# First residual gate moved to DRAM-accumulated partial sums, indexer scores regrouped by query block, and stick-breaking suffix sums split into float32r halves

A Trainium2 kernel in Tile, reviewed for correctness before it was run.

## The reference

~~~python
import jax
import jax.numpy as jnp
from jax import lax
import numpy as np
D_MODEL = 2048
BATCH = 1
SEQ = 512
DEPTH = 1
HEAD_DIM = 128
SB_HEADS = 8
DSA_HEADS = 8
IDX_HEADS = 16
IDX_DIM = 64
TOPK_MAX = 256
D_FF = 5632
CONV_WIDTH = 3
Q_BLOCK = 128
ROPE_THETA = 10000.0
NORM_EPS = 1e-6
N_MOD = 6
SB_WIDTH = SB_HEADS * HEAD_DIM
DSA_WIDTH = DSA_HEADS * HEAD_DIM
IDX_Q_WIDTH = IDX_HEADS * IDX_DIM
IN_SPLIT_SIZES = (SB_WIDTH, SB_WIDTH, SB_WIDTH, DSA_WIDTH, DSA_WIDTH, DSA_WIDTH,
                  IDX_Q_WIDTH, IDX_DIM, IDX_HEADS, D_MODEL, D_MODEL)
IN_WIDTH = 3 * SB_WIDTH + 3 * DSA_WIDTH + IDX_Q_WIDTH + IDX_DIM + IDX_HEADS + 2 * D_MODEL
kernel_name = "hybrid_stickbreak_dsa_convffn_adaln"
def rmsnorm(x, g):
    xf = x.astype(jnp.float32)
    r = xf * lax.rsqrt(jnp.mean(xf * xf, axis=-1, keepdims=True) + NORM_EPS)
    return (r * g.astype(jnp.float32)).astype(x.dtype)
def rope(t, pos):
    d = t.shape[-1]
    inv_freq = 1.0 / (ROPE_THETA ** (jnp.arange(0, d, 2, dtype=jnp.float32) / d))
    ang = pos.astype(jnp.float32)[..., None] * inv_freq
    cos = jnp.cos(ang)[:, :, None, :]
    sin = jnp.sin(ang)[:, :, None, :]
    tf = t.astype(jnp.float32)
    t1, t2 = tf[..., : d // 2], tf[..., d // 2:]
    return jnp.concatenate([t1 * cos - t2 * sin, t2 * cos + t1 * sin], axis=-1).astype(t.dtype)
def stick_breaking_attention(q, k, v):
    B, S, H, dh = q.shape
    nb = S // Q_BLOCK
    scale = dh ** -0.5
    kpos = jnp.arange(S)
    qb = q.reshape(B, nb, Q_BLOCK, H, dh).transpose(1, 0, 2, 3, 4)
    def block(args):
        q_blk, start = args
        z = jnp.einsum('bqhd,bkhd->bhqk', q_blk, k,
                       preferred_element_type=jnp.float32) * scale
        qpos = start + jnp.arange(Q_BLOCK)
        past = (kpos[None, :] < qpos[:, None])[None, None]
        log1m = jnp.where(past, -jax.nn.softplus(z), 0.0)
        after = lax.cumsum(log1m, axis=3, reverse=True) - log1m
        w = jnp.where(past, jnp.exp(jax.nn.log_sigmoid(z) + after), 0.0)
        return jnp.einsum('bhqk,bkhd->bqhd', w.astype(v.dtype), v)
    starts = jnp.arange(nb, dtype=jnp.int32) * Q_BLOCK
    out = lax.map(block, (qb, starts))
    return out.transpose(1, 0, 2, 3, 4).reshape(B, S, H, dh)
def dsa_attention(q, k, v, qi, ki, wi):
    B, S, H, dh = q.shape
    nb = S // Q_BLOCK
    topk = min(TOPK_MAX, S // 4)
    kpos = jnp.arange(S)
    starts = jnp.arange(nb, dtype=jnp.int32) * Q_BLOCK
    def per_seq(args):
        q_s, k_s, v_s, qi_s, ki_s, wi_s = args
        q_blocks = q_s.reshape(nb, Q_BLOCK, H, dh)
        qi_blocks = qi_s.reshape(nb, Q_BLOCK, IDX_HEADS, IDX_DIM)
        wi_blocks = wi_s.reshape(nb, Q_BLOCK, IDX_HEADS)
        def block(bargs):
            q_b, qi_b, wi_b, start = bargs
            qpos = start + jnp.arange(Q_BLOCK)
            dots = jnp.einsum('qhi,ki->qhk', qi_b, ki_s,
                              preferred_element_type=jnp.float32) * (IDX_DIM ** -0.5)
            score = jnp.einsum('qh,qhk->qk', wi_b.astype(jnp.float32),
                               jax.nn.relu(dots)) * (IDX_HEADS ** -0.5)
            visible = kpos[None, :] <= qpos[:, None]
            score = jnp.where(visible, score, -jnp.inf)
            _, idx = lax.top_k(score, topk)
            k_sel = k_s[idx]
            v_sel = v_s[idx]
            logits = jnp.einsum('qhd,qkhd->qhk', q_b, k_sel,
                                preferred_element_type=jnp.float32) * (dh ** -0.5)
            valid = (idx <= qpos[:, None])[:, None, :]
            p = jax.nn.softmax(jnp.where(valid, logits, -jnp.inf), axis=-1)
            return jnp.einsum('qhk,qkhd->qhd', p.astype(v_s.dtype), v_sel)
        out = lax.map(block, (q_blocks, qi_blocks, wi_blocks, starts))
        return out.reshape(S, H, dh)
    return lax.map(per_seq, (q, k, v, qi, ki, wi))
def mixer(h, pos, w_in, w_a, w_b, w_o):
    B, S, _ = h.shape
    proj = h @ w_in
    offsets = [int(o) for o in np.cumsum(IN_SPLIT_SIZES)[:-1]]
    q_a, k_a, v_a, q_b, k_b, v_b, qi, ki, wi, g_a, g_b = jnp.split(proj, offsets, axis=-1)
    y_a = stick_breaking_attention(q_a.reshape(B, S, SB_HEADS, HEAD_DIM),
                                   k_a.reshape(B, S, SB_HEADS, HEAD_DIM),
                                   v_a.reshape(B, S, SB_HEADS, HEAD_DIM))
    y_a = y_a.reshape(B, S, SB_WIDTH) @ w_a
    y_b = dsa_attention(rope(q_b.reshape(B, S, DSA_HEADS, HEAD_DIM), pos),
                        rope(k_b.reshape(B, S, DSA_HEADS, HEAD_DIM), pos),
                        v_b.reshape(B, S, DSA_HEADS, HEAD_DIM),
                        rope(qi.reshape(B, S, IDX_HEADS, IDX_DIM), pos),
                        rope(ki[:, :, None, :], pos)[:, :, 0, :],
                        wi)
    y_b = y_b.reshape(B, S, DSA_WIDTH) @ w_b
    merged = jax.nn.sigmoid(g_a) * y_a + jax.nn.sigmoid(g_b) * y_b
    return merged @ w_o
def conv_ffn(h, w_up, conv_w, conv_b, w_down):
    u = h @ w_up
    S = u.shape[1]
    up = jnp.pad(u, ((0, 0), (CONV_WIDTH - 1, 0), (0, 0)))
    u = conv_b + sum(conv_w[i] * up[:, i:i + S] for i in range(CONV_WIDTH))
    a, b = jnp.split(u, 2, axis=-1)
    return (jax.nn.silu(a) * b) @ w_down
def setup_inputs(seed: int = 0) -> dict:
    key = jax.random.key(seed)
    ks = jax.random.split(key, 16)
    f32 = jnp.float32
    def nrm(k, shape, scale):
        return jax.random.normal(k, shape, f32) * scale
    x = nrm(ks[0], (BATCH, SEQ, D_MODEL), 1.0)
    c = nrm(ks[1], (BATCH, D_MODEL), 1.0)
    offset = jax.random.randint(ks[2], (BATCH, 1), 0, 4096, dtype=jnp.int32)
    positions = offset + jnp.arange(SEQ, dtype=jnp.int32)[None, :]
    w_in = nrm(ks[3], (DEPTH, D_MODEL, IN_WIDTH), D_MODEL ** -0.5)
    w_a = nrm(ks[4], (DEPTH, SB_WIDTH, D_MODEL), SB_WIDTH ** -0.5)
    w_b = nrm(ks[5], (DEPTH, DSA_WIDTH, D_MODEL), DSA_WIDTH ** -0.5)
    w_o = nrm(ks[6], (DEPTH, D_MODEL, D_MODEL), D_MODEL ** -0.5)
    w_ada = nrm(ks[7], (DEPTH, D_MODEL, N_MOD * D_MODEL), 0.1 * D_MODEL ** -0.5)
    b_ada = nrm(ks[8], (DEPTH, N_MOD * D_MODEL), 0.01)
    g_mix = 1.0 + nrm(ks[9], (DEPTH, D_MODEL), 0.02)
    g_ffn = 1.0 + nrm(ks[10], (DEPTH, D_MODEL), 0.02)
    w_up = nrm(ks[11], (DEPTH, D_MODEL, 2 * D_FF), D_MODEL ** -0.5)
    conv_w = nrm(ks[12], (DEPTH, CONV_WIDTH, 2 * D_FF), CONV_WIDTH ** -0.5)
    conv_b = nrm(ks[13], (DEPTH, 2 * D_FF), 0.01)
    w_down = nrm(ks[14], (DEPTH, D_FF, D_MODEL), D_FF ** -0.5)
    g_final = 1.0 + nrm(ks[15], (D_MODEL,), 0.02)
    return {"x": x, "c": c, "positions": positions, "w_in": w_in, "w_a": w_a, "w_b": w_b,
            "w_o": w_o, "w_ada": w_ada, "b_ada": b_ada, "g_mix": g_mix, "g_ffn": g_ffn,
            "w_up": w_up, "conv_w": conv_w, "conv_b": conv_b, "w_down": w_down,
            "g_final": g_final}
def reference(x, c, positions, w_in, w_a, w_b, w_o, w_ada, b_ada, g_mix, g_ffn,
              w_up, conv_w, conv_b, w_down, g_final):
    c_act = jax.nn.silu(c)
    for layer in range(DEPTH):
        mod = c_act @ w_ada[layer] + b_ada[layer]
        sh1, sc1, gt1, sh2, sc2, gt2 = jnp.split(mod[:, None, :], N_MOD, axis=-1)
        h = rmsnorm(x, g_mix[layer]) * (1 + sc1) + sh1
        x = x + (1 + gt1) * mixer(h, positions, w_in[layer], w_a[layer], w_b[layer], w_o[layer])
        h = rmsnorm(x, g_ffn[layer]) * (1 + sc2) + sh2
        x = x + (1 + gt2) * conv_ffn(h, w_up[layer], conv_w[layer], conv_b[layer], w_down[layer])
    return rmsnorm(x, g_final)
_drawn_inputs = setup_inputs
def setup_inputs(seed=0):
    import zlib
    import numpy as np
    out = dict(_drawn_inputs(seed))
    spreads = {}
    factors = {'b_ada': 3.272, 'g_mix': 3.894, 'g_ffn': 3.973, 'conv_b': 7.941, 'g_final': 2.749}
    for name, (base, spread) in spreads.items():
        noise = np.random.default_rng([zlib.crc32(name.encode()), seed]).standard_normal(out[name].shape)
        drawn = base * np.exp(spread * noise) if base else spread * noise
        out[name] = jnp.asarray(drawn.astype(out[name].dtype))
    for name, factor in factors.items():
        out[name] = (out[name] * factor).astype(out[name].dtype)
    return out
~~~

## The kernel before

This version passed the check below.

Parts that the change does not touch are left out, as marked.

~~~python
from contextlib import ExitStack, contextmanager
from fractions import Fraction
import numpy as np
import concourse.bass as bass
import concourse.tile as tile
from concourse import mybir
from concourse._compat import with_exitstack
F32 = mybir.dt.float32
F32R = mybir.dt.float32r
BF16 = mybir.dt.bfloat16
I32 = mybir.dt.int32
AF = mybir.ActivationFunctionType
ALU = mybir.AluOpType
PSUM = bass.MemoryType.PSUM
P = 128
D = 2048
S = 512
KT = D // P
HD = 128
NH = 8
IDXH = 16
IDXD = 64
TOPK = 128
NQB = S // P
FF = 5632
NJ = FF // P
HALF = S // 2
MID = 16
D0, D1, D2 = 6, 2, 4
AT = [0, D0, D0 + MID, D0 + MID + D1, D0 + 2 * MID + D1]
NQ = 8
NU = 3
LAG = 1
K_ORDER = list(range(1, KT, 2)) + list(range(0, KT, 2))
SLOTS = 62
EPS = 1e-6
NEG = -1.0e30
UNSEEN = -3.0e38
TAKEN = -3.3e38
INV_FREQ = [
# ... lines 41 to 51 left out
FREQ_ORDER = list(range(0, 64, 2)) + list(range(1, 64, 2))
# ... lines 53 to 63 left out
def block_kernel(ctx: ExitStack, tc: tile.TileContext, A: dict, out: bass.AP):
    nc = tc.nc
    sb = ctx.enter_context(tc.tile_pool(name="sb", bufs=1))
    pp = ctx.enter_context(tc.tile_pool(name="pp", bufs=1, space=PSUM))
    dr = ctx.enter_context(tc.tile_pool(name="dr", bufs=1, space=bass.MemoryType.DRAM))
# ... lines 69 to 72 left out
    def t2k(tag, bufs, dt=F32, w=S):
        return sb.tile([P, w], dt, tag=tag, bufs=bufs, name=nm(tag))
    def slot(dt=F32):
        return t2k("F", SLOTS, dt)
    def acc():
        return pp.tile([P, S], F32, tag="acc", bufs=3, name=nm("acc"))
    def att():
        return pp.tile([P, S], F32, tag="att", bufs=4, name=nm("att"))
    def outs():
        return pp.tile([P, S], F32, tag="outs", bufs=1, name=nm("outs"))
# ... lines 83 to 87 left out
    const = sb.tile([P, 5, P], F32, tag="const", name="const")
    ident, ones, negones, negtri, causal = (const[:, i, :] for i in range(5))
    vec = sb.tile([P, 96 + 2 * KT], F32, tag="vec", name="vec")
# ... lines 91 to 93 left out
    AT_H, AT_L = 16, 48
    def room(i, low):
        return sb.tile([P, 1024 + (AT_L if low else AT_H)], F32R, tag=f"w{'hl'[low]}{i}", name=f"w{'hl'[low]}{i}")
    def column(tag, w, bufs=1):
        return sb.tile([P, w], F32, tag=tag, bufs=bufs, name=nm(tag))
# ... lines 99 to 103 left out
    mask = [sb.tile([P, P], BF16, tag="mask0", name="mask0")]
# ... lines 105 to 109 left out
    mask.append(sb.tile([P, P], BF16, tag="mask1", name="mask1"))
# ... lines 111 to 134 left out
    def mm3(ps, lhs, rhs, first, last, check=True):
# ... lines 136 to 138 left out
        return mm(ps, al, bh, start=False, stop=last, skip_group_check=not check)
    def cols(w, k, n=P):
        return tuple(x[:, k * n : (k + 1) * n] for x in w)
    def proj(ps, chunks, rhs, per=8):
# ... lines 143 to 280 left out
    def behind(*pins):
        with ExitStack() as stack:
            for p in pins:
                stack.enter_context(tc.issue_after(p.ins))
            yield
    def ada_end(a, b):
        o = mod[:, a:b]
        if b - a == 1:
# ... lines 289 to 310 left out
    c_half = dr.tile([1, 1024], F32, tag="c_half", name="c_half")
# ... lines 312 to 314 left out
    def rms(squares, blocks=range(NQB), bank=outs):
# ... lines 316 to 321 left out
        r = sb.tile([P, NQB], F32, tag="r", bufs=2, name=nm("r"))
# ... lines 323 to 343 left out
    def ada_tile(k):
        last = [ada_half(cb, k, half) for half in range(2)][1]
        ada_end(k, k + 1)
        return last
    def evac(ps, rows=slice(0, P), scale=None):
        o = slot()
        act(o[rows], ps[rows], AF.Copy, **({} if scale is None else {"scale": scale}))
# ... lines 351 to 402 left out
    dram = lambda name, n, w=S: [dr.tile([P, w], F32, tag=f"{name}{i}", name=f"{name}{i}") for i in range(n)]
# ... lines 404 to 411 left out
    NATIVE = (2, 4, 6, 8, 10, 12, 14)
    LATE = slice(P, S)
# ... lines 414 to 419 left out
    for k in range(KT):
        with behind(*([last] if k in (1, 2) else [] if k else [last_ada])):
            modulate(xt[k], k, 0, xt[k])
        hi, lo = slot(F32R), slot(F32R)
        last = act(hi, xt[k], AF.Copy)
        raw = load(A["w_qi"][k]) if k in NATIVE else None
        if k == 0:
# ... lines 427 to 429 left out
        elif k == 1:
# ... lines 431 to 433 left out
            with behind(second_lo):
                ada_half(cb, k + 1, 1)
                ada_end(k + 1, k + 2)
            with behind(first_lo):
                w = prep(A["w_qi"][k])
        elif k == 2:
            with behind(second_lo):
                last_mod = ada_tile(k + 1)
            with behind(last_mod):
                tt(lo, xt[k], hi.bitcast(F32), ALU.subtract)
            w = None if raw is not None else prep(A["w_qi"][k])
        else:
            with behind(*([second_lo] if k == 3 else [])):
                last_ada = [ada_tile(k + 1)] if k + 1 < KT else []
            with behind(*last_ada):
# ... lines 449 to 452 left out
                else:
                    tt(lo, xt[k], hi.bitcast(F32), ALU.subtract)
            if k != 3 and raw is None:
                w = prep(A["w_qi"][k])
        h.append((hi, lo))
        if k == 0:
            act(v0, v0, AF.Copy, scale=r_col[:, :1])
            vs = [v0] + [evac(pv[i], scale=r_col[:, i % 4 : i % 4 + 1]) for i in range(1, 8)]
            qi_ps = [acc() for _ in range(3)] + [att() for _ in range(4)] + [outs()]
        if k >= 12:
            for i in range(2 * k - 24, 2 * k - 22):
                save(vd[i], vs[i])
        for j in range(NQ):
            if raw is not None:
                mm(qi_ps[j][:, LATE], raw[:, j * P : (j + 1) * P], xt[k][:, LATE], start=False, stop=k == KT - 1)
                continue
            mm3(qi_ps[j][:, LATE], cols(w, j), [t[:, LATE] for t in h[k]], k == 0, k == KT - 1)
    for j in range(NQ):
        o = slot()
        act(o[:, LATE], qi_ps[j][:, LATE], AF.Copy)
        save(qid[j][:, LATE], o[:, LATE])
    ada_left = [(t, half) for half in range(2) for t in range(32, 80)]
    cb[1] = None
    ada_ready = []
    def ada_load(n=1, tag=("raw", 8)):
        for _ in range(min(n, len(ada_left))):
            t, half = ada_left.pop(0)
            if half and cb[1] is None:
                cb[1] = t2k("raw", 8, w=1024)
                nc.sync.dma_start(cb[1], c_half.to_broadcast([P, 1024]))
            w = t2k(*tag, w=1024)
            nc.sync.dma_start(w, A["w_ada"][t * P : (t + 1) * P, half * 1024 : (half + 1) * 1024])
            ada_ready.append((w, t, half))
    def some_ada(n=1):
        for _ in range(n):
            if not ada_ready:
                ada_load()
            if ada_ready:
                w, t, half = ada_ready.pop(0)
                stt(w, w, 1.0, cb[half], ALU.mult, ALU.mult, accum_out=macc[:, t, half : half + 1])
    TN = IDXD + IDXH
    made = []
    for k in range(0, KT, 2):
        save(hd_[k // 2], xt[k])
    td_tail = dram("tail", 1)[0]
    ps = acc()
    for c in range(2):
        w = prep(A["w_tail"][c], 8 * TN)
        for k in range(8):
            last = mm3(ps[:TN], cols(w, k, TN), h[8 * c + k], c + k == 0, c + k == 8)
        for _ in range(2):
            forms_late(len(made))
            made.append(len(made))
    save(td_tail[:TN], evac(ps, slice(0, TN))[:TN])
    xd = dram("xd", 64)
    past = t2k("w", 2)[:, :P]
    nc.sync.dma_start(const[:, 2:], A["consts"][:, 2:5])
    nc.sync.dma_start(past, A["consts"][:, 5])
    nc.gpsimd.tensor_copy(mask[0], ident)
    nc.gpsimd.tensor_copy(mask[1], past)
    for j, (src, dst) in enumerate(((A["w_x0"][0], xd[0]), (A["w_x0"][1], xd[1]))):
        ps = (acc, att)[j % 2]()
        for c in range(2):
            w = prep(src[c])
            for k in range(8):
                i = 8 * c + k
                last = mm3(ps, cols(w, k), h[i], i == 0, i == KT - 1)
                if j == c == 1 and k == 0:
                    head = unit_head(A["w_x"][0], KT // 2 * P)
                if j == 1 and k % 2:
                    p = i // 2
                    f[p]["B21"], f[p]["B22"] = halves(h[i])
# ... lines 525 to 538 left out
    def rope_tables():
        f0, f1, f2, f3, f123, f23, fr = _turn_parts()
        inv = sb.tile([64, 1], F32, tag="inv", name="inv")
# ... lines 542 to 548 left out
        for half in range(2):
            at = slice(half * HALF, (half + 1) * HALF)
            q1, q2 = (t[:, at] for t in turn)
            tmp = sb.tile([P, 5 * HALF], F32, tag="soft", name=nm("soft"))[:64]
# ... lines 553 to 590 left out
        TWO_PI = float(np.nextafter(np.float32(2 * np.pi), np.float32(0)))
# ... lines 592 to 603 left out
    def shift_values():
        both = sb.tile([P, 1024], F32, tag="soft", name=nm("soft"))
# ... lines 606 to 640 left out
    def rope(src, dst, cosv, sinv, half, n=P):
        for _ in rope_steps(src, dst, cosv, sinv, half, n, t2k("ta", 2), t2k("sp", 2)):
            pass
    td_index = dram("index", 9)
    def index_ropes():
        tabs = [t2k("T", 2) for _ in range(2)]
        for i, t in enumerate(tabs):
            save(t, rope_d[1][:, i * S : (i + 1) * S])
        def get(j):
            r = t2k("w", 2)
            if j < 8:
                save(r[:, LATE], qid[j][:, LATE])
            else:
                save(r[:TN], td_tail[:TN])
            return r
        ahead = get(0)
        yield
        for j in range(9):
            r, ahead = ahead, get(j + 1) if j < 8 else None
            soft = sb.tile([P, 10 * P], F32, tag="soft", name=nm("soft"))
            tmp = soft[:, :S], soft[:, S : 2 * S]
            if j < 8:
                yield from rope_steps(r, [r], *tabs, 32, P, *tmp, LATE)
            else:
                yield from rope_steps(r, [r[:64], r[64:]], *tabs, 32, 64, *tmp)
            at = LATE if j < 8 else slice(0, S)
            save(td_index[j][:, at], r[:, at])
            yield
    def pause():
        soft_ada = soft_halves()
        for _ in range(3):
            next(soft_ada)
            yield
        while ada_soft:
            ada_end_soft()
    ada_soft = []
    def ada_end_soft():
        w, t, half = ada_soft.pop()
        stt(w, w, 1.0, cb[half], ALU.mult, ALU.mult, accum_out=macc[:, t, half : half + 1])
    def soft_halves():
        while True:
            if ada_soft:
                ada_end_soft()
            if ada_left and not ada_left[0][1] and u < 31:
                t, half = ada_left.pop(0)
                w = sb.tile([P, 1024], F32, tag="soft", name=nm("soft"))
                nc.sync.dma_start(w, A["w_ada"][t * P : (t + 1) * P, half * 1024 : (half + 1) * 1024])
                ada_soft.append((w, t, half))
            yield
    shift = shift_values()
    def beside():
        for task in (rope_tables(), pause(), index_ropes(), shift):
            yield from task
        yield from soft_halves()
    work = beside()
    for u in range(1, 32):
        def between(i, *pins):
            if not i:
                ada_load()
            with behind(*pins):
                next(work)
                if i:
                    some_ada()
        pair = unit(A["w_x"][u - 1], f, between, None, head if u == 1 else None)
        for i, o in enumerate(pair):
            if u >= 16:
                sig = act(o, o, AF.Sigmoid)
            save(xd[2 * u + i], o)
    for _ in shift:
        pass
    while ada_soft:
        ada_end_soft()
    def fetch(src, rows=slice(0, P)):
        t = slot()
        save(t[rows], src[rows])
        return t
    h = odd
    for k in range(0, KT, 2):
        r = t2k("w", 2)
        save(r, hd_[k // 2])
        h[k] = split(r)
    def values(g, vs):
        pv = [att() for _ in range(NQB)]
        w = prep(A["w_vb"][g, 0])
        for c in range(8):
            ahead = prep(A["w_vb"][g, c + 1]) if c < 7 else None
            for k in range(2):
                i = 2 * c + k
                for b in range(NQB):
                    mm3(pv[b], cols(h[K_ORDER[i]], b), cols(w, k, S), i == 0, i == KT - 1)
                    if b % 2:
                        yield
            w = ahead
        for b in range(NQB):
            vs.append(evac(pv[b]))
    def strips(a, b, c):
        return [b[:, 3 * P : 4 * P], c[:, : 2 * P], b[:, : 3 * P], a[:, : 4 * P]]
    def of_soft(soft):
        return soft[:, 6 * P :], soft[:, : 4 * P], soft[:, 4 * P : 6 * P]
    bias = [causal]
    def queries(j):
        t = slot()
        save(t[:, LATE], td_index[j][:, LATE])
        return t
    def indexer():
        kiR = split(fetch(td_index[8]))
        tail = fetch(td_tail, slice(0, TN))
        raw = [queries(j) for j in range(2)]
        yield
        wps = outs()
        for b in range(NQB):
            nc.tensor.transpose(wps[:, b * IDXH : (b + 1) * IDXH], tail[IDXD:TN, b * P : (b + 1) * P],
                                ident[IDXD:TN, IDXD:TN])
        wi = column("wi", NQB * IDXH).rearrange("p (b h) -> p b h", b=NQB)
        nc.vector.tensor_copy(wi.rearrange("p b h -> p (b h)"), wps[:, : NQB * IDXH])
        bias.extend(slot()[:, : (b + 1) * P] for b in range(1, NQB))
        yield
        def stacked(j, a):
            hi, lo = slice(a * IDXD, (a + 1) * IDXD), slice((1 - a) * IDXD, (2 - a) * IDXD)
            both = slot(F32R)
            act(both[hi, LATE], raw[j][hi, LATE], AF.Copy)
            tt(both[lo, LATE], raw[j][hi, LATE], both[hi, LATE].bitcast(F32), ALU.subtract)
            return both
        def score(j, a, both):
            for b in range(1, NQB):
                W, sc = (b + 1) * P, bias[b]
                dots = acc()
                for i in range(2):
                    mm(dots[:, :W], both[:, b * P : (b + 1) * P], kiR[i][:, :W], start=i == 0, stop=i == 1)
                r = t2k("w", 2)
                act(r[:, :W], dots[:, :W], AF.Relu, scale=IDXD**-0.5 * IDXH**-0.5)
                weight = wi[:, b, 2 * j + a : 2 * j + a + 1]
                if j + a == 0:
                    last = ts(sc, r[:, :W], weight, None, ALU.mult)
                else:
                    last = stt(sc, r[:, :W], weight, sc, ALU.mult, ALU.add)
            return last
        pair = [stacked(0, a) for a in range(2)]
        yield
        for j in range(8):
            if j + 2 < 8:
                raw.append(queries(j + 2))
            yield score(j, 0, pair[0])
            later = [stacked(j + 1, a) for a in range(2)] if j + 1 < 8 else None
            yield score(j, 1, pair[1])
            pair = later
        for b in range(1, NQB):
            sc = bias[b][:, b * P :]
            nc.gpsimd.affine_select(out=sc, in_=sc, pattern=[[-1, P]], compare_op=ALU.is_ge, fill=UNSEEN, base=0,
                                    channel_multiplier=1)
        for b in range(1, NQB):
            sc = bias[b]
            for i in range(TOPK // 8):
                m8 = sb.tile([P, 8], F32, tag="m8", bufs=2, name=nm("m8"))
                nc.vector.max(out=m8, in_=sc)
                nc.vector.match_replace(out=sc, in_to_replace=m8, in_values=sc, imm_value=TAKEN)
                if i % 2:
                    yield
            ts(sc, sc, TAKEN, NEG, ALU.not_equal, ALU.mult)
    def run(work, n=1):
        for _ in range(n):
            last = next(work, None)
        return last
    vb = [[], []]
    index = indexer()
    run(index)
    fill = values(0, vb[0])
    for i in range(16):
        run(fill, 2)
        last = run(index, 2 if i == 15 else 1)
        if i % 2:
            with behind(*([last] if last else [])):
                some_ada(len(ada_ready))
        else:
            ada_load()
    run(fill)
    with behind(sig):
        exp_ln = nc.scalar.preload_act_table_set("natural_log_exp_and_others").ins
    pairs = [[fetch(xd[2 * i]), fetch(xd[2 * i + 1])] for i in range(1)]
    def stick_1(hd):
        q, k = pairs[hd]
        act(q, q, AF.Copy, scale=HD**-0.5)
        zs = [acc() for _ in range(3)]
        z = strips(*zs)
        soft = sb.tile([P, 10 * P], F32, tag="soft", name=nm("soft"))
        for kb in (1, 3, 2, 0):
            q0 = kb * P
            zk = z[NQB - 1 - kb]
            mm(zk, k[:, q0 : q0 + P], q[:, q0:], start=kb != 3, stop=False, skip_group_check=True)
            mm(zk[:, :P], mask[0], mask[1], start=False, stop=True, skip_group_check=True)
        for n in (1, 2, 0):
            sp = of_soft(soft)[n]
            act(sp, zs[n][:, : sp.shape[1]], AF.Abs)
        with tc.issue_after(exp_ln):
            act(soft, soft, AF.Exp, scale=-1.0)
        act(soft, soft, AF.Ln, bias=1.0)
        return zs, soft
    def stick_2(zs, soft):
        for n in (1, 2, 0):
            sp = of_soft(soft)[n]
            last = stt(sp, zs[n][:, : sp.shape[1]], 0.0, sp, ALU.max, ALU.add)
        one, two, three, _ = strips(*of_soft(soft))
        later = t2k("T", 2)
        a, b = later[:, 2 * P : 3 * P], later[:, : 2 * P]
        tt(a, two[:, P:], one, ALU.add)
        tt(b[:, :P], three[:, P : 2 * P], two[:, :P], ALU.add)
        tt(b[:, P:], three[:, 2 * P :], a, ALU.add)
        return (a, b), last
    def stick_3(zs, soft, later):
        a, b = later
        one, two, three, four = strips(*of_soft(soft))
        z1, z2, z3, z4 = strips(*zs)
        for o, i, tri in (
            (z3, three, True), (z1, one, True), (z3[:, P : 2 * P], two[:, :P], False), (z3[:, 2 * P :], a, False),
            (z2, two, True), (z2[:, P:], one, False),
            (z4, four, True), (z4[:, P : 2 * P], three[:, :P], False), (z4[:, 2 * P :], b, False),
        ):
            mm(o, negtri if tri else negones, i, start=False, stop=True, skip_group_check=True)
        w = t2k("w", 2), t2k("w", 2), t2k("sp", 2)
        for n in (1, 2, 0):
            W = (S, S, 2 * P)[n]
            act(w[n][:, :W], zs[n][:, :W], AF.Exp)
        return strips(*w)
    def stick_4(hd, w, vs):
        o = outs()
        for i, kb in enumerate((3, 1, 2, 0)):
            mm(o[:, kb * P :], vs[kb][:, hd % 4 * HD : (hd % 4 + 1) * HD], w[NQB - 1 - kb], start=i == 0, stop=i == 3,
               skip_group_check=True)
        ya[hd] = evac(o)
        if hd < 4:
            save(yad[hd], ya[hd])
            ya[hd] = None
    yad = dram("yad", 4)
    ya = [None] * NH
    fill = values(1, vb[1])
    va = [fetch(vd[b]) for b in range(NQB)]
    before = None
    fetched = {}
    def fetch_pair(hd):
        if hd < NH:
            fetched[hd] = [fetch(xd[16 + 2 * hd + i]) for i in range(2)]
    def turned(hd):
        pair = fetched.pop(hd)
        fetch_pair(hd + 1)
        for t in pair:
            rope(t, [t], cosT, sinT, 64)
        return pair
    td = dram("td", KT)
    for hd in range(NH):
        ada_load((3, 3, 2, 2, 3, 0, 0, 0)[hd])
        state = stick_1(hd)
        if hd + 1 < NH:
            pairs.append([fetch(xd[2 * hd + 2]), fetch(xd[2 * hd + 3])])
        if before:
            stick_4(*before, va)
            if hd % 4 == 0:
                va = [fetch(vd[hd + b]) for b in range(NQB)]
        run(fill, 1 if hd < 4 else 2)
        if hd == NH - 1:
            cosT, sinT = (fetch(rope_d[0][:, i * S : (i + 1) * S]) for i in range(2))
            fetch_pair(0)
            for i in range(4):
                ya[i] = fetch(yad[i])
        later, last = stick_2(*state)
        run(fill)
        with behind(last):
            run(index, 3)
            some_ada(len(ada_ready))
        before = hd, stick_3(*state, later)
        run(fill)
    run(index, 100)
    run(fill, 2)
    pairs = [turned(0)]
    run(fill, 3)
    stick_4(*before, va)
    ya = [split(o) for o in ya]
    def sparse_1(q, k):
        m = sb.tile([P, NQB], F32, tag="m", bufs=2, name=nm("m"))
        s = sb.tile([P, NQB], F32, tag="s", bufs=2, name=nm("s"))
        soft = sb.tile([P, 10 * P], F32, tag="soft", name=nm("soft"))
        lg = strips(*(acc() for _ in range(3)))
        p = strips(*of_soft(soft))
        for b in (2, 0, 1, 3):
            W = (b + 1) * P
            mm(lg[b], q[:, b * P : (b + 1) * P], k[:, :W], start=b > 0, stop=True, skip_group_check=True)
        for b in (2, 0, 1, 3):
            nc.vector.tensor_tensor_reduce(out=p[b], in0=lg[b], in1=bias[b], scale=HD**-0.5, scalar=-3.0e38,
                                           op0=ALU.add, op1=ALU.max, accum_out=m[:, b : b + 1])
        last = ts(m, m, -1.0, None, ALU.mult)
        for b in (2, 0, 1, 3):
            act(p[b], p[b], AF.Exp, bias=m[:, b : b + 1], accum_out=s[:, b : b + 1])
        return p, s, last
    def sparse_2(p, s):
        nc.vector.reciprocal(s, s)
        for b in (2, 0, 1, 3):
            last = ts(p[b], p[b], s[:, b : b + 1], None, ALU.mult)
        return last
    def sparse_3(p):
        tps = [acc() for _ in range(3)]
        tp = strips(*tps)
        pT = t2k("w", 2), t2k("T", 2), t2k("T", 2)
        for b in (2, 0, 1, 3):
            for kb in range(b + 1):
                nc.tensor.transpose(tp[b][:, kb * P : (kb + 1) * P], p[b][:, kb * P : (kb + 1) * P], ident)
        for n in (1, 2, 0):
            W = (S, S, 2 * P)[n]
            act(pT[n][:, :W], tps[n][:, :W], AF.Copy)
        return strips(*pT)
    def sparse_4(hd, pT, vs, y):
        o = outs()
        for b in range(NQB):
            for kb in range(b + 1):
                mm(o[:, b * P : (b + 1) * P], vs[kb][:, hd % 4 * HD : (hd % 4 + 1) * HD],
                   pT[b][:, kb * P : (kb + 1) * P], start=kb == 0, stop=kb == b)
        y.append(evac(o))
    def branch_a():
        w = prep(A["w_a"][0])
        g = fetch(xd[32])
        for j in range(KT):
            ahead = (prep(A["w_a"][j + 1]), fetch(xd[34 + 2 * j])) if j + 1 < KT else (None, None)
            ps = att()
            for k in range(NH):
                mm3(ps, cols(w, k), ya[k], k == 0, k == NH - 1)
                if k == 3:
                    yield
            tt(g, ps, g, ALU.mult)
            save(td[j], g)
            yield
            w, g = ahead
    y = []
    fill = branch_a()
    before = None
    for hd in range(NH):
        ada_load(2 if hd > 1 else 0)
        p, s, last = sparse_1(*pairs[hd])
        if before:
            sparse_4(*before, y)
        if hd + 1 < NH:
            pairs.append(turned(hd + 1))
        run(fill)
        with behind(last):
            some_ada(2 if hd > 1 else 0)
        ada_load(2 if hd else 0)
        last = sparse_2(p, s)
        run(fill)
        if hd > 5:
            ada_load(3)
        before = hd, sparse_3(p), vb[hd // 4]
        with behind(last):
            some_ada((2 if hd else 0) + (3 if hd > 5 else 0))
        run(fill, 2)
    y[:3] = [split(o) for o in y[:3]]
    sparse_4(*before, y)
    run(fill)
    ada_end(32, 48)
    ts(mod[:, 32:48], mod[:, 32:48], 1.0, None, ALU.add)
    y[3:] = [split(o) for o in y[3:]]
    f = []
    merged = []
    for j in range(KT):
        t = t2k("w", 2)
        save(t, td[j])
        g = fetch(xd[33 + 2 * j])
        merged.append(g)
        ps = acc()
        w = prep(A["w_b"][j])
        for k in range(NH):
            mm3(ps, cols(w, k), y[k], k == 0, k == NH - 1)
        tt(g, ps, g, ALU.mult)
        last = tt(g, g, t, ALU.add)
        if j in (0, 4, 8):
            ada_load()
        if j % 2:
            if ada_ready:
                with behind(last):
                    some_ada()
            f += forms(merged.__getitem__, j // 2, j // 2 + 1)
    x1d = [dr.tile([P, S], F32, tag=f"x1d{j}", name=f"x1d{j}") for j in range(KT)]
    x1t = dr.tile([P, NQB, D], F32, tag="x1t", name="x1t")
    x1 = []
    to_turn = []
    def turn():
        if to_turn:
            j, x = to_turn.pop(0)
            ps = outs()
            for b in range(NQB):
                nc.tensor.transpose(ps[:, b * P : (b + 1) * P], x[:, b * P : (b + 1) * P], ident)
            o = slot()
            act(o, ps, AF.Copy)
            save(x1t[:, :, j * P : (j + 1) * P], o.rearrange("p (b f) -> p b f", b=NQB))
    def between(i, *pins):
        turn()
        if u:
            with behind(*pins):
                some_ada(len(ada_ready) if i else 0)
            ada_load(1 - i)
    def residual(c, j, x, at=slice(0, S)):
        stt(c[:, at], c[:, at], mod[:, 32 + j : 33 + j], x[:, at], ALU.mult, ALU.add)
    sums = []
    L, R = slice(0, HALF), slice(HALF, S)
    def norm_late(c1, c2):
        c, sq = (c1, c2), (t2k("ta", 2), t2k("sp", 2))
        total, rstd = att(), outs()
        wide = t2k("T", 2)
        r = sb.tile([P, NQB], F32, tag="r", bufs=2, name=nm("r"))
        def add_up(t, blocks, first=False):
            for b in blocks:
                mm(total[:, b : b + 1], t[:, b * P : (b + 1) * P], ones[:, :1], start=first and b == blocks[0],
                   stop=True, skip_group_check=True)
        def tile_of(i, at):
# ... lines 1051 to 1080 left out
    for u in range(KT // 2):
# ... lines 1082 to 1086 left out
        both = sb.tile([P, 10 * P], F32, tag="soft", name=nm("soft"))
# ... lines 1088 to 1104 left out
    cw = sb.tile([P, 2 * NJ, 4], F32, tag="macc", name="cw")
    with behind(sig):
        nc.scalar.dma_start(cw, A["conv"])
    yd = [dr.tile([P, 2 * S], F32, tag=f"yd{j}", name=f"yd{j}") for j in range(NJ // 2)]
# ... lines 1109 to 1152 left out
    AHEAD = 3
# ... lines 1154 to 1193 left out
    first_two = sb.tile([P, 10 * P], F32, tag="soft", name=nm("soft"))
# ... lines 1195 to 1197 left out
    gate_row = dr.tile([1, D], F32, tag="gate", name="gate")
    gate_sum = [dr.tile([P, 1024], F32, tag=f"gates{half}", name=f"gates{half}") for half in range(2)]
    def last_gate():
        for k in range(KT):
            for half in range(2):
                w = sb.tile([P, 1024], F32, tag="soft", name=nm("soft"))
# ... lines 1204 to 1208 left out
        for b in range(4):
            w = sb.tile([P, 1024], F32, tag="soft", name=nm("soft"))
# ... lines 1211 to 1246 left out
    TB = [(t, b) for b in range(4) for t in range(NQB)]
    sumd = {tb: dr.tile([P, S], F32, tag=f"sumd{tb}", name="sumd{}{}".format(*tb)) for tb in TB}
# ... lines 1249 to 1278 left out
    def pair_ahead(first, p):
# ... lines 1280 to 1282 left out
        else:
            both = sb.tile([P, 1024], F32, tag="soft", name=nm("soft"))
# ... lines 1285 to 1298 left out
    def strassen_down(v, src, f, done, step=lambda i: None):
# ... lines 1300 to 1308 left out
        kept = []
        def ahead(g, *at):
            return [load(src[g, q]) for q in at] if g in groups else None
        loaded = ahead(0, 0, 2, 3)
# ... lines 1313 to 1390 left out
    wide = sb.tile([P, 1024], F32, tag="soft", name=nm("soft"))
# ... lines 1392 to 1423 left out
    LAST = {3: 2, 5: 3, 6: 0, 7: 1}
# ... lines 1425 to 1448 left out
    ORDER = (2, 3, 0, 1)
    def finish_tokens(t, xs, s):
        r = sb.tile([P, NQB], F32, tag="r", bufs=2, name=nm("r"))
# ... lines 1452 to 1455 left out
        for b in ORDER:
# ... lines 1457 to 1459 left out
            elif b == 0:
                ts(x, x, r[:, 3:], None, ALU.mult)
            else:
                act(x, x, AF.Copy, scale=r[:, 3:])
            nc.sync.dma_start(out[t][:, b * S : (b + 1) * S], x)
    ps, before = [], None
    for t in range(NQB):
        ahead = operands(t + 1) if t + 1 < NQB else None
        xs = {}
        s = sb.tile([P, NQB], F32, tag="s", bufs=2, name=nm("s"))
        for b in ORDER if t else range(4):
            if not ps:
                ps = bank(t)
            o = ps.pop(0)
            for k in range(D2):
                mm3(o, cols(y[k], t), last_w[b, k], k == 0, k == D2 - 1)
            x = xs[b] = base[t, b]
            added = tt(x, o, x, ALU.add)
            if b >= 2:
                tt(x, x, row[b], ALU.mult)
                tt(x, x, x1_part[b - 2], ALU.add)
            act(t2k("sp", 2), x, AF.Square, accum_out=s[:, b : b + 1])
            if t == NQB - 1 and b in (1, 2):
                with behind(added):
                    for i in (2,) if b == 2 else (3, 0):
                        tt(xs[i], xs[i], g_row[i], ALU.mult)
            if b == 3 and before:
                finish_tokens(*before)
        before = t, xs, s
        x1_part = ahead
    finish_tokens(*before)
def _layout(i):
    asc = np.ascontiguousarray
    a = {}
    a["x"] = asc(i["x"][0].T).reshape(KT, P, S)
    a["c"] = asc(i["c"])
    a["positions"] = asc(i["positions"])
    a["inv_freq"] = np.array(INV_FREQ, np.float32)[FREQ_ORDER].reshape(64, 1)
    r, c = np.arange(P)[:, None], np.arange(P)[None, :]
    a["consts"] = asc(np.stack([
        (r == c).astype(np.float32),
        np.ones((P, P), np.float32),
        -np.ones((P, P), np.float32),
        -(r >= c).astype(np.float32),
        np.where(c <= r, 0.0, NEG).astype(np.float32),
        np.where(r < c, 0.0, NEG).astype(np.float32),
    ], axis=1))
    col = lambda v: v.reshape(-1, P).T
    a["vecs"] = asc(np.concatenate([col(i["b_ada"][0]), col(i["g_mix"][0]), col(i["g_ffn"][0])], axis=1))
    a["g_row"] = asc(i["g_final"]).reshape(1, D)
    ada = i["w_ada"][0]
    a["w_ada"] = asc(ada[:, : 5 * D].T)
    a["w_gate"] = asc(ada[:, 5 * D :]).reshape(KT, P, D)
    a["b_gate"] = asc(i["b_ada"][0][5 * D :]).reshape(1, D)
    a["c_col"] = asc(i["c"][0].reshape(KT, P).T)
    w = i["w_in"][0]
    rot = np.array(FREQ_ORDER)
    head = np.concatenate([rot, 64 + rot])
    heads = (np.arange(NH)[:, None] * HD + head[None, :]).ravel()
    def tiles(m):
        k, n = m.shape
        return asc(m.reshape(k // 1024, 8, P, n // P, P).transpose(3, 0, 2, 1, 4)).reshape(n // P, k // 1024, P, 1024)
    sec = lambda n: w[:, n * 1024 : (n + 1) * 1024]
    qi = sec(6)
    a["w_qi"] = asc(qi).reshape(KT, P, NQ * P)
    tn = IDXD + IDXH
    a["w_tail"] = asc(w[:, 7168:7248].reshape(2, 8, P, tn).transpose(0, 2, 1, 3)).reshape(2, P, 8 * tn)
    a["w_va"] = asc(sec(2)).reshape(KT, P, 1024)
    a["w_vb"] = asc(sec(5).reshape(KT, P, 2, S)[K_ORDER].reshape(8, 2, P, 2, S).transpose(3, 0, 2, 1, 4)).reshape(
        2, 8, P, 2 * S)
    a["w_a"] = tiles(i["w_a"][0])[:, 0]
    a["w_b"] = tiles(i["w_b"][0])[:, 0]
    def quarters(m1, m2):
        k, n = m1.shape
        m = np.stack([m1, m2]).reshape(2, k // 256, 2, P, n // P, P)
        return asc(m.transpose(4, 0, 2, 3, 1, 5)).reshape(n // P, 4, P, k // 2)
    a["w_x0"] = np.stack([tiles(sec(n)[:, :P])[0] for n in range(2)])
    a["w_x"] = np.concatenate([
        quarters(sec(0)[:, P:], sec(1)[:, P:]), quarters(sec(3)[:, heads], sec(4)[:, heads]),
        quarters(w[:, 7248 : 7248 + D], w[:, 7248 + D :]),
    ])
    wo = i["w_o"][0].reshape(D, KT // 2, 2, P)
    a["w_o"] = quarters(wo[:, :, 0].reshape(D, -1), wo[:, :, 1].reshape(D, -1))
    up = i["w_up"][0]
    first = up.reshape(D, 2, NJ, P)[:, :, :NU].transpose(0, 2, 1, 3)
    a["w_up0"] = asc(first).reshape(KT, P, 2 * NU * P)
    a["w_up"] = quarters(up[:, NU * P : FF], up[:, FF + NU * P :])
    cv = np.concatenate([i["conv_w"][0], i["conv_b"]], axis=0)
    a["conv"] = asc(cv.reshape(4, 2, NJ, P).transpose(3, 2, 1, 0)).reshape(P, 2 * NJ, 4)
    wd = i["w_down"][0]
    def plain(first, n):
        m = wd[first * P : (first + n) * P].reshape(n // 2, 2, P, 4, S)
        return asc(m.transpose(3, 0, 2, 1, 4)).reshape(4, n // 2, P, 2 * S)
    def strassen(first):
        m = wd[first * P : (first + MID) * P].reshape(MID // 4, 2, 2, P, 2, 2, S)
        return asc(m.transpose(4, 0, 5, 2, 3, 1, 6)).reshape(2, MID // 4, 4, P, 2 * S)
    a["w_down0"] = plain(AT[0], D0)
    a["w_down1"] = strassen(AT[1])
# ... lines 1558 to 1561 left out
def kernel(**inputs):
    import concourse.bacc as _bacc
    from concourse.bass_utils import run_bass_kernel_spmd as _run
    arrays = _layout({k: np.asarray(v) for k, v in inputs.items()})
    nc = _bacc.Bacc("TRN2", target_bir_lowering=False, num_devices=1)
    aps, maps = {}, {}
    for name, a in arrays.items():
        maps[f"in_{name}"] = a
        aps[name] = nc.dram_tensor(f"in_{name}", a.shape, mybir.dt.from_np(a.dtype), kind="ExternalInput").ap()
    out = nc.dram_tensor("out_x", (NQB, P, D), F32, kind="ExternalOutput").ap()
# ... lines 1572 to 1576 left out
~~~

## The change

The third modulation vector no longer goes through VectorE multiply-accumulates. ScalarE scales rows of `w_mix` by the activated condition, accumulating DMAs add them up in DRAM, the rows are folded to eight, and one small matmul with a 0/1 `pick` matrix delivers `mod[:, 32:48]`. The indexer keeps all sixteen stacked query operands and scores one query block at a time, so top-k rounds of block 1 run while later blocks are scored. The stick-breaking sums use high and low float32r parts against an exact float32r copy of the constants, with the widest strip handled one step later.

~~~diff
--- before.py
+++ after.py
@@ -470,9 +470,9 @@
     for j in range(NQ):
         o = slot()
         act(o[:, LATE], qi_ps[j][:, LATE], AF.Copy)
         save(qid[j][:, LATE], o[:, LATE])
-    ada_left = [(t, half) for half in range(2) for t in range(32, 80)]
+    ada_left = [(t, half) for half in range(2) for t in range(48, 80)]
     cb[1] = None
     ada_ready = []
     def ada_load(n=1, tag=("raw", 8)):
         for _ in range(min(n, len(ada_left))):
@@ -686,8 +686,44 @@
                 w = sb.tile([P, 1024], F32, tag="soft", name=nm("soft"))
                 nc.sync.dma_start(w, A["w_ada"][t * P : (t + 1) * P, half * 1024 : (half + 1) * 1024])
                 ada_soft.append((w, t, half))
             yield
+    mix_sum = [dr.tile([P, S], F32, tag=f"mix{b}", name=f"mix{b}") for b in range(4)]
+    def mix_gate():
+        ahead = None
+        for n in range(4 * KT + 1):
+            if ahead:
+                k, b, w = ahead
+                act(w, w, AF.Copy, scale=c_col[:, k : k + 1])
+                save(mix_sum[b], w, **({"accum_op": ALU.add} if k else {}))
+            if n < 4 * KT:
+                k, b = divmod(n, 4)
+                w = slot()
+                nc.sync.dma_start(w, A["w_mix"][k, :, b * S : (b + 1) * S])
+                ahead = k, b, w
+            yield
+        for rows in (64, 32, 16, 8):
+            parts_ = []
+            for s in mix_sum:
+                t = slot()[:, : 4 * rows]
+                save(t, s[rows : 2 * rows].rearrange("r (h c) -> (r h) c", c=4 * rows))
+                parts_.append(t)
+            yield
+            for s, t in zip(mix_sum, parts_):
+                save(s[:rows].rearrange("r (h c) -> (r h) c", c=4 * rows), t, accum_op=ALU.add)
+            yield
+        x, pick = slot()[:, :P], slot()[:, :KT]
+        save(pick, A["pick"])
+        for b, s in enumerate(mix_sum):
+            save(x[32 * b : 32 * b + 32], s[:8].rearrange("r (j f) -> (r j) f", f=P))
+        yield
+        yield
+        ps = outs()
+        mm(ps[:, :KT], x, pick, start=True, stop=True)
+        stt(mod[:, 32:48], ps[:, :KT], 1.0, b_ada[:, 32:48], ALU.add, ALU.add)
+        yield
+    mix, calls = mix_gate(), [0]
+    next(mix)
     shift = shift_values()
     def beside():
         for task in (rope_tables(), pause(), index_ropes(), shift):
             yield from task
@@ -698,8 +734,11 @@
             if not i:
                 ada_load()
             with behind(*pins):
                 next(work)
+                calls[0] += 1
+                if not 13 <= calls[0] < 20:
+                    next(mix)
                 if i:
                     some_ada()
         pair = unit(A["w_x"][u - 1], f, between, None, head if u == 1 else None)
         for i, o in enumerate(pair):
@@ -760,44 +799,54 @@
             both = slot(F32R)
             act(both[hi, LATE], raw[j][hi, LATE], AF.Copy)
             tt(both[lo, LATE], raw[j][hi, LATE], both[hi, LATE].bitcast(F32), ALU.subtract)
             return both
-        def score(j, a, both):
-            for b in range(1, NQB):
-                W, sc = (b + 1) * P, bias[b]
-                dots = acc()
-                for i in range(2):
-                    mm(dots[:, :W], both[:, b * P : (b + 1) * P], kiR[i][:, :W], start=i == 0, stop=i == 1)
-                r = t2k("w", 2)
-                act(r[:, :W], dots[:, :W], AF.Relu, scale=IDXD**-0.5 * IDXH**-0.5)
-                weight = wi[:, b, 2 * j + a : 2 * j + a + 1]
-                if j + a == 0:
-                    last = ts(sc, r[:, :W], weight, None, ALU.mult)
-                else:
-                    last = stt(sc, r[:, :W], weight, sc, ALU.mult, ALU.add)
-            return last
-        pair = [stacked(0, a) for a in range(2)]
-        yield
-        for j in range(8):
-            if j + 2 < 8:
-                raw.append(queries(j + 2))
-            yield score(j, 0, pair[0])
-            later = [stacked(j + 1, a) for a in range(2)] if j + 1 < 8 else None
-            yield score(j, 1, pair[1])
-            pair = later
-        for b in range(1, NQB):
+        ops = []
+        def score(n, b):
+            W, sc = (b + 1) * P, bias[b]
+            dots = acc()
+            for i in range(2):
+                mm(dots[:, :W], ops[n][:, b * P : (b + 1) * P], kiR[i][:, :W], start=i == 0, stop=i == 1)
+            r = t2k("w", 2)
+            act(r[:, :W], dots[:, :W], AF.Relu, scale=IDXD**-0.5 * IDXH**-0.5)
+            weight = wi[:, b, n : n + 1]
+            if n == 0:
+                return ts(sc, r[:, :W], weight, None, ALU.mult)
+            return stt(sc, r[:, :W], weight, sc, ALU.mult, ALU.add)
+        def seen(b):
             sc = bias[b][:, b * P :]
             nc.gpsimd.affine_select(out=sc, in_=sc, pattern=[[-1, P]], compare_op=ALU.is_ge, fill=UNSEEN, base=0,
                                     channel_multiplier=1)
-        for b in range(1, NQB):
+        def chosen(b):
             sc = bias[b]
             for i in range(TOPK // 8):
                 m8 = sb.tile([P, 8], F32, tag="m8", bufs=2, name=nm("m8"))
                 nc.vector.max(out=m8, in_=sc)
                 nc.vector.match_replace(out=sc, in_to_replace=m8, in_values=sc, imm_value=TAKEN)
                 if i % 2:
                     yield
             ts(sc, sc, TAKEN, NEG, ALU.not_equal, ALU.mult)
+        for j in range(8):
+            if j + 2 < 8:
+                raw.append(queries(j + 2))
+            ops.extend(stacked(j, a) for a in range(2))
+            for a in range(2):
+                last = score(2 * j + a, 1)
+            yield last
+        seen(1)
+        rounds = chosen(1)
+        for b in range(2, NQB):
+            for n in range(0, 2 * IDXH // 2, 2):
+                for i in range(2):
+                    last = score(n + i, b)
+                if n % 8 in (2, 6) and n < 14:
+                    with behind(last):
+                        next(rounds)
+                yield last
+            seen(b)
+        yield from rounds
+        for b in range(2, NQB):
+            yield from chosen(b)
     def run(work, n=1):
         for _ in range(n):
             last = next(work, None)
         return last
@@ -806,14 +855,9 @@
     run(index)
     fill = values(0, vb[0])
     for i in range(16):
         run(fill, 2)
-        last = run(index, 2 if i == 15 else 1)
-        if i % 2:
-            with behind(*([last] if last else [])):
-                some_ada(len(ada_ready))
-        else:
-            ada_load()
+        run(index, (25 * i + 25) // 16 - 25 * i // 16)
     run(fill)
     with behind(sig):
         exp_ln = nc.scalar.preload_act_table_set("natural_log_exp_and_others").ins
     pairs = [[fetch(xd[2 * i]), fetch(xd[2 * i + 1])] for i in range(1)]
@@ -827,40 +871,64 @@
             q0 = kb * P
             zk = z[NQB - 1 - kb]
             mm(zk, k[:, q0 : q0 + P], q[:, q0:], start=kb != 3, stop=False, skip_group_check=True)
             mm(zk[:, :P], mask[0], mask[1], start=False, stop=True, skip_group_check=True)
-        for n in (1, 2, 0):
+        return zs, soft
+    def softplus(zs, soft, some):
+        for n in some:
             sp = of_soft(soft)[n]
             act(sp, zs[n][:, : sp.shape[1]], AF.Abs)
+        part = soft[:, : 6 * P] if 1 in some else soft[:, 6 * P :]
         with tc.issue_after(exp_ln):
-            act(soft, soft, AF.Exp, scale=-1.0)
-        act(soft, soft, AF.Ln, bias=1.0)
-        return zs, soft
+            act(part, part, AF.Exp, scale=-1.0)
+        act(part, part, AF.Ln, bias=1.0)
+        his, los = [], []
+        for n in some:
+            sp = of_soft(soft)[n]
+            stt(sp, zs[n][:, : sp.shape[1]], 0.0, sp, ALU.max, ALU.add)
+        for n in some:
+            sp = of_soft(soft)[n]
+            his.append(t2k("sp" if n == 2 else "ta", 2, F32R)[:, : sp.shape[1]])
+            act(his[-1], sp, AF.Copy)
+            los.append(slot(F32R)[:, : sp.shape[1]])
+            last = tt(los[-1], sp, his[-1].bitcast(F32), ALU.subtract)
+        return his, los, last
     def stick_2(zs, soft):
-        for n in (1, 2, 0):
-            sp = of_soft(soft)[n]
-            last = stt(sp, zs[n][:, : sp.shape[1]], 0.0, sp, ALU.max, ALU.add)
-        one, two, three, _ = strips(*of_soft(soft))
-        later = t2k("T", 2)
-        a, b = later[:, 2 * P : 3 * P], later[:, : 2 * P]
-        tt(a, two[:, P:], one, ALU.add)
-        tt(b[:, :P], three[:, P : 2 * P], two[:, :P], ALU.add)
-        tt(b[:, P:], three[:, 2 * P :], a, ALU.add)
-        return (a, b), last
-    def stick_3(zs, soft, later):
-        a, b = later
-        one, two, three, four = strips(*of_soft(soft))
+        his, los, last = softplus(zs, soft, (1, 2))
+        with behind(last):
+            one, two, three, _ = strips(*of_soft(soft))
+            later = t2k("T", 2)
+            a, b = later[:, 2 * P : 3 * P], later[:, : 2 * P]
+            tt(a, two[:, P:], one, ALU.add)
+            tt(b[:, :P], three[:, P : 2 * P], two[:, :P], ALU.add)
+            last = tt(b[:, P:], three[:, 2 * P :], a, ALU.add)
+        with behind(last):
+            four = softplus(zs, soft, (0,))
+        return a, b, his, los, four
+    def sums_of(products):
+        for o, i, tri in products:
+            for t in i:
+                mm(o, exact[:, tri * P : tri * P + P] if len(i) > 1 else negones, t, start=False, stop=True,
+                   skip_group_check=True)
+    def stick_3(zs, later):
+        a, b, his, los, _ = later
+        one, two, three = ([p[n] for p in (strips(his[0], his[0], his[1]), strips(los[0], los[0], los[1]))]
+                           for n in range(3))
         z1, z2, z3, z4 = strips(*zs)
-        for o, i, tri in (
-            (z3, three, True), (z1, one, True), (z3[:, P : 2 * P], two[:, :P], False), (z3[:, 2 * P :], a, False),
+        sums_of((
+            (z3, three, True), (z1, one, True), (z3[:, P : 2 * P], cols(two, 0), False), (z3[:, 2 * P :], (a,), False),
             (z2, two, True), (z2[:, P:], one, False),
-            (z4, four, True), (z4[:, P : 2 * P], three[:, :P], False), (z4[:, 2 * P :], b, False),
-        ):
-            mm(o, negtri if tri else negones, i, start=False, stop=True, skip_group_check=True)
+            (z4[:, P : 2 * P], cols(three, 0), False), (z4[:, 2 * P :], (b,), False),
+        ))
         w = t2k("w", 2), t2k("w", 2), t2k("sp", 2)
-        for n in (1, 2, 0):
+        for n in (1, 2):
             W = (S, S, 2 * P)[n]
             act(w[n][:, :W], zs[n][:, :W], AF.Exp)
+        return w
+    def stick_5(zs, later, w):
+        his, los, _ = later[4]
+        sums_of(((strips(*zs)[3], (his[0], los[0]), True),))
+        act(w[0], zs[0], AF.Exp)
         return strips(*w)
     def stick_4(hd, w, vs):
         o = outs()
         for i, kb in enumerate((3, 1, 2, 0)):
@@ -869,8 +937,10 @@
         ya[hd] = evac(o)
         if hd < 4:
             save(yad[hd], ya[hd])
             ya[hd] = None
+    exact = slot(F32R)[:, : 2 * P]
+    act(exact, const[:, 2:4].rearrange("p a c -> p (a c)"), AF.Copy)
     yad = dram("yad", 4)
     ya = [None] * NH
     fill = values(1, vb[1])
     va = [fetch(vd[b]) for b in range(NQB)]
@@ -886,28 +956,29 @@
             rope(t, [t], cosT, sinT, 64)
         return pair
     td = dram("td", KT)
     for hd in range(NH):
-        ada_load((3, 3, 2, 2, 3, 0, 0, 0)[hd])
         state = stick_1(hd)
         if hd + 1 < NH:
             pairs.append([fetch(xd[2 * hd + 2]), fetch(xd[2 * hd + 3])])
         if before:
             stick_4(*before, va)
             if hd % 4 == 0:
                 va = [fetch(vd[hd + b]) for b in range(NQB)]
-        run(fill, 1 if hd < 4 else 2)
+        run(fill)
         if hd == NH - 1:
             cosT, sinT = (fetch(rope_d[0][:, i * S : (i + 1) * S]) for i in range(2))
             fetch_pair(0)
             for i in range(4):
                 ya[i] = fetch(yad[i])
-        later, last = stick_2(*state)
-        run(fill)
-        with behind(last):
-            run(index, 3)
-            some_ada(len(ada_ready))
-        before = hd, stick_3(*state, later)
+        later = stick_2(*state)
+        run(mix)
+        with behind(later[4][2]):
+            run(index, 3 if hd < 3 else 2)
+        w = stick_3(state[0], later)
+        run(fill, 1 if hd < 4 else 2)
+        run(mix)
+        before = hd, stick_5(state[0], later, w)
         run(fill)
     run(index, 100)
     run(fill, 2)
     pairs = [turned(0)]
@@ -979,22 +1050,21 @@
             pairs.append(turned(hd + 1))
         run(fill)
         with behind(last):
             some_ada(2 if hd > 1 else 0)
-        ada_load(2 if hd else 0)
+            run(mix)
+        ada_load()
         last = sparse_2(p, s)
         run(fill)
-        if hd > 5:
-            ada_load(3)
+        if hd > 3:
+            ada_load()
         before = hd, sparse_3(p), vb[hd // 4]
         with behind(last):
-            some_ada((2 if hd else 0) + (3 if hd > 5 else 0))
+            some_ada(2 if hd > 3 else 1)
         run(fill, 2)
     y[:3] = [split(o) for o in y[:3]]
     sparse_4(*before, y)
     run(fill)
-    ada_end(32, 48)
-    ts(mod[:, 32:48], mod[:, 32:48], 1.0, None, ALU.add)
     y[3:] = [split(o) for o in y[3:]]
     f = []
     merged = []
     for j in range(KT):
@@ -1509,8 +1579,11 @@
     a["g_row"] = asc(i["g_final"]).reshape(1, D)
     ada = i["w_ada"][0]
     a["w_ada"] = asc(ada[:, : 5 * D].T)
     a["w_gate"] = asc(ada[:, 5 * D :]).reshape(KT, P, D)
+    a["w_mix"] = asc(ada[:, 2 * D : 3 * D]).reshape(KT, P, D)
+    q, j = np.arange(P)[:, None], np.arange(KT)[None, :]
+    a["pick"] = asc(((q // 32 == j // 4) & (q % 4 == j % 4)).astype(np.float32))
     a["b_gate"] = asc(i["b_ada"][0][5 * D :]).reshape(1, D)
     a["c_col"] = asc(i["c"][0].reshape(KT, P).T)
     w = i["w_in"][0]
     rot = np.array(FREQ_ORDER)
~~~

## The check

The check is the build for the chip, then a run in the instruction-level simulator with its race detector on. The run must end, and the outputs must be finite and agree with the reference within bounds. The ways it can end:

A. it passes
B. a data race: two accesses to the same memory (SBUF, PSUM or DRAM) that nothing orders, a PSUM bank conflict among them
C. a semaphore race: a wait that different increments can meet, or an increment or clear that is not ordered with a wait and can change what the wait sees
D. deadlock or hang: instructions wait on each other for ever, whether the build finds the cycle, the simulator stops, or the run times out
E. NaN or inf turns up in an output or on the way
F. wrong values: finite, but they differ from the reference by more than the check allows
G. a read of memory that was never written or still holds another tile's data, or an access out of bounds
H. the build refuses the kernel: no space, an operand or instruction that the hardware rules do not allow, or a check of the builder such as low-precision accumulation
I. the chip stops the program with an error

## The review, before the run

**Generator counts.** `mix_gate` yields 65 times in its load loop, 8 in the folds, 2 after the gathers and 1 at the end: 76. There is one call at creation. `between` appears to run twice per unit (`ada_load(1 - i)` implies i is 0 or 1), so 31 units give 62 calls, less the 7 skipped. That makes 56, so the bare `next(mix)` cannot exhaust. The stick loop adds 16, reaching 72. The sparse loop adds 8, so `stt(mod[:, 32:48], ...)` is emitted at sparse head 3, well before `residual` reads it.

**Indexer counts and the acc banks.** `zs` holds all three `acc` banks, so a score emitted inside the stick loop would deadlock. Scores end before yield 1+1+8+8+8 = 26. One early run plus the telescoping `(25 * i + 25) // 16 - 25 * i // 16` (sum 25) gives exactly 26. `rounds` has 8 yields and 6 bare `next` calls (n = 2, 6, 10 for two blocks), so no StopIteration. The remaining 18 yields meet 9+10 runs, then `run(index, 100)`.

**F slots (62).** During `values(0)`: h 32, `ops` 16, `kiR` 2, bias 3, the waiting mix tile 1, or 54 live plus a few raw queries. `ops` dies before `vb[0]`, `va` and `exact` are written. The first stick head needs about 32+4+3+4+2+1, plus 3 `los` and 1 mix tile, near 52. Later heads release h as `values(1)` advances, so the four fold tiles fit. In the units the mix adds one live tile. If the seven half-width forms take 56 slots, the output pair and this tile make 59.

**Small tags.** `ta`: two `his` per head, both dead after `stick_5`. `sp`: `his[1]` and `w[2]`, with the previous `w[2]` released by `stick_4` first. `w`: two, and no score uses that tag in the stick loop any longer. `soft` and `T` each have one live tile per head. All fit.

**Gate arithmetic.** The first pass (k = 0) writes without `accum_op`, so nothing unwritten is added. Folds view `s[rows:2*rows]` as 128 rows of 256, 128, 64 and 32, which merge legally because the rows are contiguous. Tile orders the DRAM tile accesses. The gather puts row r, block j of bank b at partition 32b+4r+j, which `pick` selects. Columns 2D:3D are gt1. The `+1` moved into `stt`, and the old `ada_end(32, 48)` and increment are gone, so it is applied once. Accumulating DMA must come from the GpSimd queue (Trainium skill, "DMA: Bandwidth & Descriptors"). `save` is hidden, but every other queue is named explicitly, and `gate_sum` suggests the same use.

**Stick sums.** `const[:, 2:4]` is negones then negtri, matching `tri * P`. All nine products survive, with `z4`/four moved to `stick_5`. `softplus(zs, soft, (0,))` reads `zs[0]` in `stick_2` before `stick_3` adds to it. -1 and 0 are exact, and hi+lo keeps nearly all fp32 bits. Adds use start=False onto columns the QK products already wrote, so the written-bit rule holds (Trainium skill, "PSUM — Partial Sum Buffer"). Every float32r operand is produced by an instruction writing that dtype.

**Remaining modulation tiles.** 64 half tiles: 31 in units, 24 in sparse, 3 in the merge, at least 3 soft, and up to 7 in the w_o units. Loads and `some_ada` balance, so `macc[48:80]` fills.

**Least trusted place.** Half 0 now has 32 tiles, so `cb[1] = t2k("raw", 8, w=1024)` is taken late in the w_x units, where weight quarters also use `raw`. A pending soft tile could keep `cb[0]` live across that point. If `cb[0]` is also a raw tile, one extra slot is needed for a moment. The w_o units already run with `cb[1]` plus one ada tile, so the steady state fits; only that overlap is unproved. `c_col` being activated and defined this early is also hidden.

A 77, B 3, C 1, D 8, E 1, F 4, G 2, H 3, I 1.

Forecast: A.

## The result

The version passed the check. It also gave the right result on a Trainium2 chip.

## Why

The result is a pass in the simulator and a right result on a chip. No trial with a part left out is shown, so every "would have" below is not run.

**The DRAM sums.** For k = 0 the line `save(mix_sum[b], w, **({"accum_op": ALU.add} if k else {}))` writes plainly, so nothing is added to unwritten bytes. The fifteen later adds into each `mix_sum[b]` hit the same bytes and must run one after another. The Trainium skill, "DMA: Bandwidth & Descriptors", says an accumulating DMA reads its destination and writes it later with nothing holding the bytes between. The order comes from `mix_sum` being Tile's own DRAM tiles, whose accesses are tracked. Each fold reads `s[rows : 2 * rows]` and adds into `s[:rows]`, which are disjoint; the next fold reads rows just added to, again ordered by tracking. An accumulate at k = 0 would have met the simulator's NaN fill.

**The final matmul.** Row r and column group j of bank b land on partition 32b + 4r + j. `pick` is one where `q // 32 == j // 4` and `q % 4 == j % 4`, so column 4b + j sums exactly the eight remaining rows of its group. A wrong group size there would have given finite wrong gates. The `+1` occurs once, in the `stt` on `mod[:, 32:48]`. The old `ada_end(32, 48)` had to go as well, because `ada_left` now starts at tile 48 and those columns of `macc` are no longer filled by it.

**When the gate is ready.** `mix_gate` yields 65 + 8 + 2 + 1 = 76 times. With two `between` calls per unit, it advances 1 + 62 - 7 = 56 times up to the end of the units, then 16 times in the stick loop. The 76th advance falls at hd = 3 of the sparse loop, before `residual` reads `mod`. Its bank from `outs()` follows the `sparse_4` emitted in that trip (for head 2), whose `evac` frees the single slot.

**The indexer.** All scores are emitted within the first 26 advances: 1 from the first `run(index)` and 25 from the telescoping count. The six bare `next(rounds)` calls stay under the 8 yields of `chosen(1)`; a ninth call would have raised StopIteration. The remaining 18 yields fit in 9 + 10 runs. Keeping scores out of the stick loop avoids competition for the three `acc` banks that `zs` holds. It is not shown to be strictly necessary: the earlier version passed with its last score on the 19th advance, inside head 0 of the stick loop. A way out there was `zs[2]`, whose Exp writes a tile of tag `sp` and so could free a bank without waiting for the `w` tiles.

**The stick sums.** `softplus(zs, soft, (0,))` reads `zs[0]` in `stick_2`, before `stick_3` adds to `z4`; Tile keeps that write after the reads. All nine products remain, one of them in `stick_5`, and the Exp of `zs[0]` moved with it. Leaving that Exp in `stick_3` would have read an incomplete sum. `exact` holds negones then negtri, which agrees with `tri * P`. -1 and 0 survive rounding, and the `los` tiles carry what the `his` tiles drop, up to their own rounding.

**Small tags.** `ta` holds two `his` per head. `sp` holds `his[1]` and `w[2]`, and the previous head's `w[2]` is last read by `stick_4`, which stands before `stick_2`.

Not settled: the peak use of the 62 slots, the moment when `cb[0]` and `cb[1]` overlap, and the margin of the numeric bounds. The pass shows only that they suffice. The body of `save` and the reason for skipping calls 13 to 19 stand in no printed line.

## On a chip

A simulator pass leaves open whether the repeated accumulating DMAs into `mix_sum` are really kept apart on silicon, where a write landing between an accumulate's read and write is lost, by the rule cited under Why. The chip run gave the right result here, but no number of repeats is shown.

## The review in hindsight

The forecast was right. What decided it was counting each generator against its callers: 76 yields of `mix_gate`, 26 advances of the indexer before the stick loop, six `next(rounds)` against eight yields. The partition formula 32b+4r+j checked against `pick` settled the most likely source of wrong values.

One step is too strong: "so a score emitted inside the stick loop would deadlock". It assumed that no bank can come free while `zs` is live. The same count applied to the earlier code shows otherwise. That indexer yields three times before its first score and once per score, sixteen in all. Its callers advance it 1 + 15 + 2 = 18 times before the stick loop. `score(7, 1, pair[1])` was therefore emitted in head 0, after `stick_1` and before `stick_3`, and that version passed. `zs[2]` can be released through an Exp into an `sp` tile, so the banks do not all wait on the scores. The forecast did not suffer, since the new code emits no score there.

The slot total for `F` leaned on estimates for parts not printed, such as "If the seven half-width forms take 56 slots"; that part was marked as conditional, and the pass shows only that the slots suffice.

## What to carry to other kernels

When work is spread over generators, count yields against every caller, and find the trip on which the last value is produced and the first trip that needs it. When sums move to accumulating DMAs, check that the first write is plain and that each later access of the same bytes is ordered after the one before. Before calling a shared PSUM tag a deadlock, apply the same count to the version that passed and look for one tile that can be released without the waiter.
